# A change to a kernel

A Trainium2 kernel in Tile for eight cores. Each change is traced through the code before it is run; then its result is given, and at the end why.

## The inputs

From the reference program:

~~~python
D_MODEL = 1024
BATCH = 1
SEQ = 512
DEPTH = 2
GRID_W = 64
CTX_LEN = 256
EPS = 1e-6
D_LRU = 384
LRU_BLOCKS = 6
LRU_BLOCK_DIM = D_LRU // LRU_BLOCKS
LRU_CONV = 4
LRU_C = 8.0
MLA_HEADS = 6
MLA_NOPE = 64
MLA_ROPE = 32
MLA_V = 64
MLA_Q_RANK = 384
MLA_KV_RANK = 256
MLA_SCALE = (MLA_NOPE + MLA_ROPE) ** -0.5
ROPE_PAIRS = MLA_ROPE // 4
ROPE_THETA = 10000.0
ATTN_BLOCK = 128
D_HY = 256
HY_CONV = 3
HY_ORDER = 2
HY_BANDS = 8
HY_EMB = 1 + 2 * HY_BANDS
HY_FFN = 64
D_MIX = D_LRU + MLA_HEADS * MLA_V + D_HY
D_IN = 2 * D_LRU + MLA_Q_RANK + MLA_KV_RANK + MLA_ROPE + 3 * D_HY
IN_SPLITS = [D_LRU, 2 * D_LRU, 2 * D_LRU + MLA_Q_RANK,
             2 * D_LRU + MLA_Q_RANK + MLA_KV_RANK,
             2 * D_LRU + MLA_Q_RANK + MLA_KV_RANK + MLA_ROPE]
PEER_HEADS = 8
PEER_NKEYS = 128
PEER_EXPERTS = PEER_NKEYS * PEER_NKEYS
PEER_DQ = 256
PEER_TOPK = 16
PEER_BLOCK = 128
kernel_name = "hybrid_rglru_mla_hyena_peer_prefix_dit"
F32 = jnp.float32
~~~

The reference program's inputs, by name, type and shape, before any split over the cores:

~~~text
x: bfloat16 [1, 512, 1024]
c: bfloat16 [1, 1024]
ctx: bfloat16 [1, 256, 1024]
c_ctx: bfloat16 [1024]
w_mod: bfloat16 [2, 1024, 6144]
b_mod: bfloat16 [2, 6144]
norm1_g: bfloat16 [2, 1024]
norm2_g: bfloat16 [2, 1024]
w_in: bfloat16 [2, 1024, 2208]
w_out: bfloat16 [2, 1024, 1024]
lru_conv_w: bfloat16 [2, 4, 384]
lru_conv_b: bfloat16 [2, 384]
lru_wr: bfloat16 [2, 2, 6, 64, 64]
lru_br: bfloat16 [2, 2, 384]
lru_wi: bfloat16 [2, 2, 6, 64, 64]
lru_bi: bfloat16 [2, 2, 384]
lru_lambda: bfloat16 [2, 2, 384]
mla_q_norm_g: bfloat16 [2, 384]
mla_wqb: bfloat16 [2, 384, 576]
mla_kv_norm_g: bfloat16 [2, 256]
mla_wkvb: bfloat16 [2, 256, 768]
hy_conv_w: bfloat16 [2, 3, 768]
hy_conv_b: bfloat16 [2, 768]
hy_f_w1: bfloat16 [2, 17, 64]
hy_f_b1: bfloat16 [2, 64]
hy_f_w2: bfloat16 [2, 64, 64]
hy_f_b2: bfloat16 [2, 64]
hy_f_w3: bfloat16 [2, 64, 1024]
hy_f_freq: bfloat16 [2, 64]
hy_decay: bfloat16 [2, 4, 256]
hy_skip: bfloat16 [2, 2, 256]
peer_wq: bfloat16 [2, 1024, 2048]
peer_keys: bfloat16 [2, 2, 128, 128]
peer_u: bfloat16 [2, 16384, 1024]
peer_v: bfloat16 [2, 16384, 1024]
final_g: bfloat16 [1024]
~~~

## The kernel

This version passes the check below. Parts that the changes do not touch are left out, as marked.

~~~python
import math
import ml_dtypes
import numpy as np
import concourse.bass as bass
import concourse.tile as tile
from concourse import mybir
BF = mybir.dt.bfloat16
FH = mybir.dt.float16
F32 = mybir.dt.float32
U32 = mybir.dt.uint32
ALU = mybir.AluOpType
ACT = mybir.ActivationFunctionType
AX = mybir.AxisListType
GROUPS = [list(range(8))]
CORES = ("core_a", "core_b", "hbm")
EPS = 1e-6
MLA_SCALE = 96.0 ** -0.5
TWO_PI = 2.0 * math.pi
def dbg(name, ap):
    pass
def input_shard_spec():
    return {
        "x": (None, CORES, None),
        "ctx": (None, CORES, None),
        "w_mod": (None, None, CORES),
        "b_mod": (None, CORES),
        "peer_u": (None, CORES, None),
        "peer_v": (None, CORES, None),
    }
# ... lines 30 to 36 left out
    fwd = np.concatenate([re, im], axis=1)
# ... lines 38 to 43 left out
    fwd = fwd.reshape(4, 128, 1024).transpose(1, 0, 2).reshape(128, 4096)
    inv = inv.reshape(8, 128, 512).transpose(1, 0, 2).reshape(128, 4096)
    return fwd.astype(np.float16), inv.astype(np.float16)
def _zfeat():
    cols = []
    for L in (512, 256):
        t = np.arange(L, dtype=np.float32) / np.float32(L)
        bands = np.linspace(1e-4, 7, 8, dtype=np.float32)
        w = np.float32(2 * math.pi) * t[:, None] * bands[None, :]
        cols.append(np.concatenate([t[:, None], np.cos(w), np.sin(w)], axis=1).T)
    return np.concatenate(cols, axis=1).astype(np.float32)
def _trow():
    return np.concatenate([np.arange(L, dtype=np.float32) / L for L in (512, 256)])
def _rope():
    inv = 10000.0 ** (-np.arange(8, dtype=np.float32) / 8)
    out = np.zeros((8, 96, 2, 32), np.float32)
    out[:, :, 0, :] = 1.0
    for r in range(8):
        for j in range(64):
            ar, ac = r * inv, j * inv
            out[r, j, 0] = np.concatenate([np.cos(ar), np.cos(ar), np.cos(ac), np.cos(ac)])
            out[r, j, 1] = np.concatenate([-np.sin(ar), np.sin(ar), -np.sin(ac), np.sin(ac)])
    return out
def exchange(tc, items):
    nc = tc.nc
    with tc.collective(
        replica_groups=GROUPS, shared_outs=[o for o, _, _ in items], sems=1
    ) as cc:
        sem = cc.sems[0]
        inc = 0
        for out, in_, kind in items:
            if kind == "ag":
                inc += cc.remote_dma_broadcast_einops(
                    out, in_, remote_sem=sem, repeat="R p f -> S p R f"
                )
            else:
                inc += cc.remote_dma_broadcast_einops(
                    out, in_, remote_sem=sem, rearrange="R p S f -> S p R f"
                )
        cc.wait_inc(sem, inc, acquire=[o for o, _, _ in items])
CAND = [16 // (a + 1) for a in range(16)]
def kernel(tc, ins, outs):
    nc = tc.nc
    V, S, T, G = nc.vector, nc.scalar, nc.tensor, nc.gpsimd
    D = nc.sync
# ... lines 89 to 93 left out
    ):
        def keep(shape, dt, name):
            return kp.tile(shape, dt, name=name)
        def work(shape, dt, name, tag=None, bufs=1):
            return wp.tile(shape, dt, name=name, tag=tag or name, bufs=bufs)
        def sm(dt=F32, n=512):
            return pp.tile([128, n], dt, name="sm", tag="sm", bufs=4)
        def bg():
            return pp.tile([128, 2, 512], F32, name="bg", tag="bg", bufs=2)
# ... lines 103 to 115 left out
        c_iota = nc.inline_tensor(
            np.tile(np.arange(128), (128, 1)).astype(np.float16), name="c_iota"
# ... lines 118 to 124 left out
        c_code = nc.inline_tensor(np.tile(code, (128, 1)).astype(np.int32), name="c_code")
        cin = keep([128, 2, 8], BF, "cin")
        D.dma_start(out=cin[:, 0, :], in_=ins["c"][0, :].rearrange("(p k) -> p k", p=128))
        D.dma_start(out=cin[:, 1, :], in_=ins["c_ctx"][:].rearrange("(p k) -> p k", p=128))
        wmod = []
        wmod2 = work([128, 2, 8, 768], BF, "wmod2", tag="act")
# ... lines 131 to 136 left out
        S.dma_start(out=xin[0:64, :], in_=ins["x"][0])
        S.dma_start(out=xin[64:96, :], in_=ins["ctx"][0])
        idf = keep([128, 128], F32, "idf")
        S.dma_start(out=idf[:], in_=c_id[:])
        ident = keep([128, 128], BF, "ident")
        V.tensor_copy(out=ident[:], in_=idf[:])
        idh = keep([128, 128], FH, "idh")
        V.tensor_copy(out=idh[:], in_=idf[:])
        R = {}
# ... lines 146 to 149 left out
            def __init__(self, n, which):
                self.st = work([n, 128], BF, f"st{which}")
                V.memset(self.st[:], 0.0)
                self.n, self.which, self.row = n, which, 0
            def add(self, name, n, src, cols=128, at=0, advance=True, shape=None, eng=None):
                dst = self.st[self.row : self.row + n, at : at + cols]
                if shape is not None:
                    dst = dst.rearrange("r (a b) -> r a b", a=shape)
                (eng or D).dma_start(out=dst, in_=src)
                R[name] = (self.which, self.row)
                if advance:
                    self.row += n
            def done(self):
                assert self.row == self.n
                p = sm(BF, 1024)
                T.transpose(p[:, 0 : self.n], self.st[:], ident[0 : self.n, 0 : self.n])
                V.tensor_copy(out=vecs[self.which][:], in_=p[:, 0 : self.n])
        def vr(name, i, n):
            w, r = R[name]
            return vecs[w][:, r + i : r + i + n]
        def vc(name, i=0, p0=0, p1=128):
            w, r = R[name]
            return vecs[w][p0:p1, r + i : r + i + 1]
        def filter_vectors():
            rc = Rows(10, 2)
            rc.add("fb1", 2, ins["hy_f_b1"][:, :], cols=64, eng=G)
            rc.add("ffr", 2, ins["hy_f_freq"][:, :], cols=64, eng=G)
            rc.add("fb2", 2, ins["hy_f_b2"][:, :], cols=64, eng=G)
            rc.add("dec", 2, ins["hy_decay"][:, :, h32], shape=4)
            R["skip"] = (2, rc.row)
            D.dma_start(
                out=rc.st[rc.row : rc.row + 2, :].rearrange("r (o d c) -> r o d c", o=2, d=2)[:, :, 0, :],
                in_=ins["hy_skip"][:, :, h32],
            )
            rc.row += 2
            rc.done()
        def late_vectors():
            rb = Rows(40, 1)
            rb.add("fg", 8, ins["final_g"].rearrange("(j p) -> j p", p=128), eng=G)
            rb.add("qg", 6, ins["mla_q_norm_g"].rearrange("l (j p) -> (l j) p", p=128), eng=G)
            rb.add("kvg", 4, ins["mla_kv_norm_g"].rearrange("l (j p) -> (l j) p", p=128), eng=G)
            rb.add("lcw", 8, ins["lru_conv_w"][:, :, b64].rearrange("l j c -> (l j) c"), cols=64)
            rb.add("lcb", 2, ins["lru_conv_b"][:, b64], cols=64, advance=False)
            rb.add("lcb", 2, ins["lru_conv_b"][:, b64], cols=64, at=64)
            for nm, key in (("br", "lru_br"), ("bi", "lru_bi"), ("lam", "lru_lambda")):
                rb.add(nm, 2, ins[key][:, :, b64], shape=2)
            rb.add("hcw", 6, ins["hy_conv_w"].rearrange("l j (g c) -> (l j) g c", g=3)[:, :, h32], cols=96, shape=3)
            rb.done()
        ones = keep([128, 128], BF, "ones")
        V.memset(ones[:], 1.0)
        sel = keep([128, 128], FH, "sel")
        iota = keep([128, 128], FH, "iota")
        iox = keep([128, 128, 12], FH, "iox")
        codes = keep([128, 178], U32, "codes")
# ... lines 204 to 215 left out
        V.memset(lp[:], 0.0)
        kvTs = keep([128, 5, 96], BF, "kvTs")
        V.memset(kvTs[:], 0.0)
        V.memset(kvTs[96:97, 4, 0:64], -1e30)
        ra = Rows(44, 0)
        ra.add("b_mod", 12, ins["b_mod"].rearrange("l (j p) -> (l j) p", p=128), eng=S)
        ra.add("n1g", 16, ins["norm1_g"].rearrange("l (j p) -> (l j) p", p=128), eng=S)
        ra.add("n2g", 16, ins["norm2_g"].rearrange("l (j p) -> (l j) p", p=128), eng=S)
        ra.done()
        sil = keep([128, 4, 8], BF, "sil")
        cf = keep([128, 2, 8], F32, "cf")
        th0 = keep([128, 2, 8], F32, "th0")
        S.activation(th0[:], cin[:], ACT.Tanh, scale=0.5)
        V.scalar_tensor_tensor(out=cf[:], in0=th0[:], scalar=1.0, in1=cin[:], op0=ALU.add, op1=ALU.mult)
        V.tensor_scalar(out=cf[:], in0=cf[:], scalar1=0.5, scalar2=None, op0=ALU.mult)
        V.tensor_copy(out=sil[:, 0:2, :], in_=cf[:])
        V.tensor_tensor(out=sil[:, 2:4, :], in0=cf[:], in1=sil[:, 0:2, :], op=ALU.subtract)
        mods = {}
        def modulation(l):
            mp = sm()
            for j in range(6):
                for k in range(8):
                    T.matmul(mp[:, j * 4 : j * 4 + 4], wmod[l][:, k, j * 128 : (j + 1) * 128],
                             sil[:, :, k], start=(k == 0), stop=(k == 7))
            mpv = mp[:, 0:24].rearrange("p (j s r) -> p j s r", j=6, s=2)
            ml = keep([128, 6, 2], F32, f"ml{l}")
            V.tensor_tensor(
                out=ml[:], in0=mpv[:, :, 0, :],
                in1=vr("b_mod", 6 * l, 6).unsqueeze(2).to_broadcast([128, 6, 2]),
                op=ALU.add)
            V.tensor_tensor(out=ml[:], in0=ml[:], in1=mpv[:, :, 1, :], op=ALU.add)
            mg = keep([128, 8, 12], F32, f"mg{l}")
            exchange(tc, [(mg[:], ml[:].rearrange("p j r -> p (j r)"), "ag")])
            mv = mg[:].rearrange("p R (j r) -> p (R j) r", r=2)
            ac = keep([128, 2, 8, 2], F32, f"ac{l}")
            for n, (kind, gname) in enumerate(((1, "n1g"), (4, "n2g"))):
                gc = vr(gname, 8 * l, 8).unsqueeze(2).to_broadcast([128, 8, 2])
                V.scalar_tensor_tensor(out=ac[:, n], in0=mv[:, kind * 8 : kind * 8 + 8, :], scalar=1.0,
                                       in1=gc, op0=ALU.add, op1=ALU.mult)
            mods[l] = (mv, ac)
        def rsqrt_cols(out_ap, in_ap, scale):
            p = in_ap.shape[0]
            S.activation(out_ap, in_ap, ACT.Sqrt, scale=scale, bias=epsc[0:p, :])
            V.reciprocal(out=out_ap, in_=out_ap)
        def norm_mod(l, n, T_, name):
# ... lines 261 to 273 left out
            for a, b, ty in segs:
                A = ac[:, n, :, ty : ty + 1].to_broadcast([128, 8, b - a])
                B = mv[:, 24 * n : 24 * n + 8, ty : ty + 1].to_broadcast([128, 8, b - a])
# ... lines 277 to 279 left out
        def add_gated(l, kind, ps_ap, c0, c1, ta, tb):
            mv, _ = mods[l]
            for a, b, ty in ((0, 64, 0), (64, 96, 1)):
                a, b = max(a, ta), min(b, tb)
                if a >= b:
                    continue
                gt = mv[:, kind * 8 + c0 : kind * 8 + c1, ty : ty + 1].to_broadcast([128, c1 - c0, b - a])
                tmp = work([128, c1 - c0, b - a], F32, f"ag{ty}", tag=f"ag{ty}", bufs=2)
                V.tensor_tensor(out=tmp[:], in0=ps_ap[:, :, a - ta : b - ta], in1=gt, op=ALU.mult)
                V.tensor_tensor(out=xT[:, c0:c1, a:b], in0=xT[:, c0:c1, a:b], in1=tmp[:], op=ALU.add)
        def load_mla(l, W):
            w_in = ins["w_in"][l]
            wi3 = w_in.rearrange("(k p) n -> p k n", p=128)
            W["mla"] = []
            for n in range(2):
                wm = work([128, 4, 672], BF, f"w_mla{n}", tag=("gsA", "gsB")[n])
                D.dma_start(out=wm[:], in_=wi3[:, 4 * n : 4 * n + 4, 768:1440])
                W["mla"].append(wm)
        def load_own(l, W, dep=None):
            wi3 = ins["w_in"][l].rearrange("(k p) n -> p k n", p=128)
            W["own"] = work([128, 8, 224], BF, "w_own", tag="wqB")
            if dep is not None:
                hold(W["own"][0:1, 0, 0:224:32], dep)
            D.dma_start(out=W["own"][:, :, 0:64], in_=wi3[:, :, b64])
            D.dma_start(out=W["own"][:, :, 64:128], in_=wi3[:, :, bass.ds(blk * 64 + 384, 64)])
            for g in range(3):
                D.dma_start(out=W["own"][:, :, 128 + 32 * g : 160 + 32 * g],
                            in_=wi3[:, :, bass.ds(pid * 32 + 1440 + 256 * g, 32)])
        def load_q(l, W, dep=None):
# ... lines 309 to 317 left out
            for c in range(2):
                for hh in range(2):
                    tp = sm(BF, 1024)
                    for h3 in range(3):
                        h = hh * 3 + h3
                        T.transpose(tp[:, h3 * 128 : h3 * 128 + 128], W["kvb"][:, c, h * 128 : h * 128 + 128], ident[:])
                    for half in range(2):
                        V.tensor_copy(
                            out=W["kT"][64 * half : 64 * half + 64, hh * 3 : hh * 3 + 3, c * 128 : c * 128 + 128],
                            in_=tp[0:64, 0:384].rearrange("p (h c) -> p h c", h=3))
        def load_rest(l, W):
            W["g"] = work([64, 2, 2, 64], BF, "w_g")
            for n, key in enumerate(("lru_wr", "lru_wi")):
                D.dma_start(out=W["g"][:, n], in_=ins[key][l, :, bass.ds(blk, 1)].rearrange("d o i e -> i (d o) e"))
            W["hd"] = work([97, 3, 96], BF, "w_hd")
            V.memset(W["hd"][:], 0.0)
            D.dma_start(out=W["hd"][96:97, 1, :].rearrange("p (g c) -> p g c", g=3),
                        in_=ins["hy_conv_b"][l : l + 1].rearrange("o (g c) -> o g c", g=3)[:, :, h32])
            for j in range(3):
                V.tensor_scalar(out=W["hd"][0:96, j, :], in0=idf[0:96, 0:96], scalar1=vc("hcw", 3 * l + j, 0, 96),
                                scalar2=None, op0=ALU.mult)
            W["ld"] = work([64, 4, 128], BF, "w_ld")
            for j in range(4):
                for h in range(2):
                    V.tensor_scalar(out=W["ld"][:, j, 64 * h : 64 * h + 64], in0=idf[0:64, 0:64],
                                    scalar1=vc("lcw", 4 * l + j, 0, 64), scalar2=None, op0=ALU.mult)
            sp = work([128, 8], F32, "sp")
            lam = vc("lam", l)
            V.tensor_scalar(out=sp[:, 0:1], in0=lam, scalar1=-1.0, scalar2=0.0, op0=ALU.mult, op1=ALU.max)
            V.scalar_tensor_tensor(out=sp[:, 1:2], in0=sp[:, 0:1], scalar=2.0, in1=lam, op0=ALU.mult, op1=ALU.add)
            S.activation(sp[:, 1:2], sp[:, 1:2], ACT.Exp, scale=-1.0)
            V.tensor_scalar(out=sp[:, 2:3], in0=sp[:, 1:2], scalar1=1.0, scalar2=None, op0=ALU.add)
            S.activation(sp[:, 3:4], sp[:, 2:3], ACT.Ln)
            V.tensor_scalar(out=sp[:, 4:5], in0=sp[:, 2:3], scalar1=-1.0, scalar2=1e-30, op0=ALU.add, op1=ALU.max)
            V.reciprocal(out=sp[:, 4:5], in_=sp[:, 4:5])
            V.tensor_tensor(out=sp[:, 3:4], in0=sp[:, 3:4], in1=sp[:, 4:5], op=ALU.mult)
            V.tensor_tensor(out=sp[:, 3:4], in0=sp[:, 3:4], in1=sp[:, 1:2], op=ALU.mult)
            V.tensor_scalar(out=sp[:, 5:6], in0=sp[:, 1:2], scalar1=-0.5, scalar2=1.0, op0=ALU.mult, op1=ALU.add)
            V.tensor_tensor(out=sp[:, 5:6], in0=sp[:, 5:6], in1=sp[:, 1:2], op=ALU.mult)
            V.tensor_tensor(out=sp[:, 3:4], in0=sp[:, 3:4], in1=sp[:, 5:6], op=ALU.max)
            V.tensor_tensor(out=sp[:, 3:4], in0=sp[:, 3:4], in1=sp[:, 0:1], op=ALU.add)
            W["s"] = work([128, 4], F32, "w_s")
            V.tensor_scalar(out=W["s"][:, 0:1], in0=sp[:, 3:4], scalar1=-4.0, scalar2=None, op0=ALU.mult)
            V.tensor_scalar(out=W["s"][:, 1:2], in0=sp[:, 3:4], scalar1=-8.0, scalar2=None, op0=ALU.mult)
            V.tensor_scalar(out=W["s"][:, 2:3], in0=vc("br", l), scalar1=0.5, scalar2=None, op0=ALU.mult)
            V.tensor_scalar(out=W["s"][:, 3:4], in0=vc("bi", l), scalar1=0.5, scalar2=None, op0=ALU.mult)
        def load_wo(l, W):
            W["o"] = work([128, 11, 1024], BF, "w_o", tag="act")
            w_out = ins["w_out"][l]
            G.memset(W["o"][64:128, 6:8, :], 0.0)
            D.dma_start(out=W["o"][32:64, 0:8, :], in_=w_out[768:1024].rearrange("(s p) n -> p s n", p=32))
            D.dma_start(out=W["o"][64:128, 0:6, :], in_=w_out[0:384].rearrange("(s p) n -> p s n", p=64))
            D.dma_start(out=W["o"][0:32, 0:8, :], in_=w_out[768:1024].rearrange("(s p) n -> p s n", p=32))
            D.dma_start(out=W["o"][:, 8:11, :], in_=w_out[384:768].rearrange("(s p) n -> p s n", p=128))
        def load_dft(dep=None):
            fwd = work([128, 4, 1024], FH, "fwd", tag="A8")
            if dep is not None:
                hold(fwd[0:1, 0, 0:1], dep)
            D.dma_start(out=fwd[:].rearrange("p a b -> p (a b)"), in_=c_fwd[:])
            inv = work([128, 8, 512], FH, "inv", tag="B8")
            if dep is not None:
                hold(inv[0:1, 0, 0:1], dep)
            D.dma_start(out=inv[:].rearrange("p a b -> p (a b)"), in_=c_inv[:])
            return fwd, inv
        def sin_layer(l, ps, bias, nm):
            arg = work([64, 2, 384], F32, "sarg", tag="m3c")
            V.tensor_scalar(out=arg[:], in0=ps[0:64, :, 0:384], scalar1=bias, scalar2=vc("ffr", l, 0, 64),
                            op0=ALU.add, op1=ALU.mult)
            kk = work([64, 2, 384], F32, "skk", tag="m3d")
            MAGIC = 12582912.0
# ... lines 388 to 392 left out
            S.activation(hh[:], arg[:], ACT.Sin)
            return hh
        def filter_load(l):
            w1f = work([17, 64], BF, "hw1")
            G.dma_start(out=w1f[:], in_=ins["hy_f_w1"][l])
            w1 = work([17, 64], F32, "hw1f")
            V.tensor_copy(out=w1[:], in_=w1f[:])
            w2 = work([64, 64], BF, "hw2")
            G.dma_start(out=w2[:], in_=ins["hy_f_w2"][l])
            w3 = work([64, 4, 32], BF, "hw3")
            D.dma_start(out=w3[:], in_=ins["hy_f_w3"][l].rearrange("i (g c) -> i g c", g=4)[:, :, h32])
            z = work([17, 768], F32, "hz", tag="m3e")
            G.dma_start(out=z[:], in_=c_z[:])
            trow = work([128, 768], F32, "htr", tag="m3a")
            G.dma_start(out=trow[:], in_=c_t[0:1, :].partition_broadcast(128))
            return w1, w2, w3, z, trow
        def filter_taps(l, w1, w2, w3, z, trow):
            p1 = bg()
            for n in range(2):
                T.matmul(p1[0:64, n, 0:384], w1[:], z[:, n * 384 : n * 384 + 384], start=True, stop=True)
            h1 = sin_layer(l, p1, vc("fb1", l, 0, 64), "a")
            p2 = bg()
            for n in range(2):
                T.matmul(p2[0:64, n, 0:384], w2[:], h1[:, n, :], start=True, stop=True)
            h2 = sin_layer(l, p2, vc("fb2", l, 0, 64), "b")
            p3 = bg()
            for n in range(2):
                T.matmul(p3[:, n, 0:384], w3[:].rearrange("i g c -> i (g c)"), h2[:, n, :], start=True, stop=True)
            nd = work([128, 1], F32, "hnd")
            V.tensor_scalar(out=nd[:], in0=vc("dec", l), scalar1=-1.0, scalar2=None, op0=ALU.mult)
            kT = work([128, 768], F32, "hk", tag="m3b")
            S.activation(trow[:], trow[:], ACT.Exp, scale=nd[:])
            V.tensor_tensor(out=kT[:].rearrange("p (a b) -> p a b", a=2), in0=p3[:, :, 0:384],
                            in1=trow[:].rearrange("p (a b) -> p a b", a=2), op=ALU.mult)
            ss = work([128, 2], F32, "hss")
            for n, (a, b) in enumerate(((0, 512), (512, 768))):
                S.activation(trow[:, a:b], kT[:, a:b], ACT.Square, accum_out=ss[:, n : n + 1])
            rsqrt_cols(ss[:], ss[:], 1.0)
            kh = work([128, 768], FH, "hkh", tag="mjunk")
            for n, (a, b) in enumerate(((0, 512), (512, 768))):
                V.tensor_scalar(out=kT[:, a:b], in0=kT[:, a:b], scalar1=ss[:, n : n + 1], scalar2=None, op0=ALU.mult)
                for o in range(2):
                    V.memset(kT[64 * o + 32 : 64 * o + 64, a : a + 1], 0.0)
                V.tensor_tensor(out=kT[:, a : a + 1], in0=kT[:, a : a + 1], in1=vc("skip", l), op=ALU.add)
            V.tensor_copy(out=kh[:], in_=kT[:])
            return kh
        def hyena_spectra(l, kh, fwd):
            pm = work([128, 2, 6, 2, 32], FH, "hpm", tag="unB")
            for t2 in range(2):
                tp = sm(FH, 1024)
                for t in range(3):
                    tt = t2 * 3 + t
                    T.transpose(tp[:, t * 128 : t * 128 + 128], kh[:, tt * 128 : tt * 128 + 128], idh[:])
                kt = work([128, 3, 2, 2, 32], F32, "hkt", tag="unA")
                V.tensor_copy(out=kt[:].rearrange("p a b c d -> p (a b c d)"), in_=tp[:, 0:384])
                for n, op in enumerate((ALU.add, ALU.subtract)):
                    V.tensor_tensor(out=pm[:, n, t2 * 3 : t2 * 3 + 3], in0=kt[:, :, :, 0, :], in1=kt[:, :, :, 1, :], op=op)
            KA = work([128, 4, 2, 2, 32], F32, f"hKA{l}")
            KB = work([128, 4, 2, 2, 32], F32, f"hKB{l}")
            KN = work([1, 2, 2, 32], F32, f"hKN{l}")
            kp_ = bg()
            for half in range(2):
                for c in range(4):
                    o4 = kp_[:, half, c * 128 : c * 128 + 128].rearrange("p (s w) -> p s w", s=2)
                    for kk in range(4):
                        fc = fwd[:, kk, half * 512 + c * 128 : half * 512 + c * 128 + 128]
                        if kk < 2:
                            rhs = pm[:, half, kk : kk + 5 : 4].rearrange("p s o w -> p s (o w)")
                            T.matmul(o4, fc, rhs, start=(kk == 0), stop=False, skip_group_check=True)
                        else:
                            rhs = pm[:, half, kk].rearrange("p o w -> p (o w)")
                            T.matmul(o4[:, 0, :], fc, rhs, start=False, stop=(kk == 3), skip_group_check=True)
            nyq = sm()
            for kk in range(4):
                if kk < 2:
                    rhs = pm[:, 0, kk : kk + 5 : 4].rearrange("p s o w -> p s (o w)")
                    T.matmul(nyq[0:1, 0:128].rearrange("p (s w) -> p s w", s=2), fwd[:, kk, 512:513], rhs,
                             start=(kk == 0), stop=False, skip_group_check=True)
                else:
                    rhs = pm[:, 0, kk].rearrange("p o w -> p (o w)")
                    T.matmul(nyq[0:1, 0:64], fwd[:, kk, 512:513], rhs, start=False, stop=(kk == 3), skip_group_check=True)
            fl = "p c s o w -> p (c s o w)"
            sc = 1.0 / 32.0
            V.tensor_scalar(out=KA[:].rearrange(fl), in0=kp_[:, 0, :], scalar1=sc, scalar2=None, op0=ALU.mult)
            V.tensor_scalar(out=KB[:].rearrange(fl), in0=kp_[:, 1, :], scalar1=sc, scalar2=None, op0=ALU.mult)
            V.tensor_scalar(out=KN[:].rearrange("p s o w -> p (s o w)"), in0=nyq[0:1, 0:128], scalar1=sc, scalar2=None, op0=ALU.mult)
            V.memset(KB[0:1, 0:1].rearrange(fl), 0.0)
            return KA, KB, KN
        def lru_load(l, pl, need_ctx):
            S.activation(lp[:, 2:514], pl[0:64, 0, :], ACT.Copy)
            V.tensor_copy(out=lp[:, 517:773], in_=pl[0:64, 1, 0:256])
            gl = work([128, 768], F32, "gl", tag="m3a")
            S.activation(gl[64:128, 256:768], pl[64:128, 0, :], ACT.Gelu_apprx_tanh)
            if need_ctx:
                S.activation(gl[64:128, 0:256], pl[64:128, 1, 0:256], ACT.Gelu_apprx_tanh)
            return gl
        def lru_stage(l, W, gl, need_ctx):
            xcb = work([128, 768], FH, "xcb")
            for c0, n, src in ((256, 512, 0), (0, 256, 515)):
                cv = sm()
                for j in range(4):
                    T.matmul(cv[:, 0:n], W["ld"][:, j, :], lp[:, src + j : src + j + n], start=(j == 0), stop=(j == 3))
                V.tensor_scalar(out=xcb[:, c0 : c0 + n], in0=cv[:, 0:n], scalar1=vc("lcb", l), scalar2=None, op0=ALU.add)
            tg = []
            for n in range(2):
                tt = work([128, 768], F32, f"tg{n}", tag=("m3b", "m3c")[n])
                for hf in range(2):
                    gp = sm()
                    T.matmul(gp[:, 0:384], W["g"][:, n].rearrange("i d e -> i (d e)"),
                             xcb[0:64, hf * 384 : hf * 384 + 384], start=True, stop=True)
                    S.activation(tt[:, hf * 384 : hf * 384 + 384], gp[:, 0:384], ACT.Tanh, scale=0.5,
                                 bias=W["s"][:, 2 + n : 3 + n])
                tg.append(tt)
            tr, ti = tg
            V.scalar_tensor_tensor(out=ti[:], in0=ti[:], scalar=1.0, in1=xcb[:], op0=ALU.add, op1=ALU.mult)
            a = work([128, 768], F32, "la", tag="m3d")
            th = work([128, 768], F32, "lth", tag="m3e")
            S.activation(th[:], tr[:], ACT.Tanh, scale=W["s"][:, 0:1], bias=W["s"][:, 0:1])
            S.activation(a[:], tr[:], ACT.Exp, scale=W["s"][:, 0:1], bias=W["s"][:, 0:1])
            S.activation(tr[:], tr[:], ACT.Exp, scale=W["s"][:, 1:2], bias=W["s"][:, 1:2])
            V.scalar_tensor_tensor(out=th[:], in0=tr[:], scalar=1.0, in1=th[:], op0=ALU.add, op1=ALU.mult)
            S.activation(th[:], th[:], ACT.Sqrt, scale=-0.25)
            V.tensor_tensor(out=th[:], in0=th[:], in1=ti[:], op=ALU.mult)
            h = work([128, 768], FH, "lh")
            V.tensor_tensor_scan(out=h[0:64, :], data0=a[0:64, :], data1=th[0:64, :], initial=0.0, op0=ALU.mult, op1=ALU.add)
            V.tensor_tensor_scan(out=h[64:128, 255::-1], data0=a[64:128, 255::-1], data1=th[64:128, 255::-1],
                                 initial=0.0, op0=ALU.mult, op1=ALU.add)
            V.tensor_tensor_scan(out=h[64:128, 767:255:-1], data0=a[64:128, 767:255:-1], data1=th[64:128, 767:255:-1],
                                 initial=h[64:128, 0:1], op0=ALU.mult, op1=ALU.add)
            return h
        def lru_finish(h, gl, need_ctx):
            for c0, n, t0 in ((256, 512, 0), (0, 256, 64))[: 2 if need_ctx else 1]:
                hs = sm()
                T.matmul(hs[:, 0:n], sel[:], h[:, c0 : c0 + n], start=True, stop=True)
                V.tensor_tensor(out=yT[64:128, :, t0 : t0 + n // 8], in0=hs[64:128, 0:n].rearrange("p (s t) -> p s t", s=8),
                                in1=gl[64:128, c0 : c0 + n].rearrange("p (s t) -> p s t", s=8), op=ALU.mult)
        def hyena_load(ph, need_ctx):
            S.activation(hxp[0:96, 1:513], ph[0:96, 0, :], ACT.Copy)
            if need_ctx:
                V.tensor_copy(out=hxp[0:96, 515:771], in_=ph[0:96, 1, 0:256])
        def hyena_stage(l, W, KA, KB, KN, fwd, inv, need_ctx):
            NS = 2 if need_ctx else 1
# ... lines 535 to 546 left out
            def x2_part():
                for n, (w, src) in enumerate(((512, 0), (256, 514))[:NS]):
                    x2 = sm()
                    for j in range(3):
                        T.matmul(x2[32 * n : 32 * n + 32, 0:w], W["hd"][:, j, 64:96], hxp[:, src + j : src + j + w],
                                 start=(j == 0), stop=(j == 2))
                    S.activation(x2s[32 * n : 32 * n + 32, 0:w], x2[32 * n : 32 * n + 32, 0:w], ACT.Copy)
            W_ = 32 * NS
            def spectrum(zt, o):
# ... lines 556 to 566 left out
                Y = work([128, 8, NS, 32], FH, "sY")
# ... lines 568 to 602 left out
        def rope_apply(out_ap, x_ap, n, T_, nm):
            C = rope[0:T_, 0, :].unsqueeze(1).to_broadcast([T_, n, 32])
            t1 = work([96, n, 32], F32, f"rt{nm}")
            V.tensor_tensor(out=t1[0:T_], in0=x_ap, in1=C, op=ALU.mult)
            t2 = work([96, n, 2, 2, 8], F32, f"ru{nm}")
            xv = x_ap.rearrange("p n (a h d) -> p n a h d", a=2, h=2)
            Sv = rope[0:T_, 1, :].rearrange("p (a h d) -> p a h d", a=2, h=2)
            for ax in range(2):
                for hf in range(2):
                    V.tensor_tensor(out=t2[0:T_, :, ax, hf], in0=xv[:, :, ax, 1 - hf],
                                    in1=Sv[:, ax, hf].unsqueeze(1).to_broadcast([T_, n, 8]), op=ALU.mult)
            V.tensor_tensor(out=out_ap, in0=t1[0:T_], in1=t2[0:T_].rearrange("p n a h d -> p n (a h d)"), op=ALU.add)
        xT = keep([128, 8, 96], F32, "xT")
        xtp = sm(BF, 1024)
        for c in range(8):
            T.transpose(xtp[:, c * 96 : (c + 1) * 96], xin[:, c * 128 : (c + 1) * 128], ident[0:96, 0:96])
        V.tensor_copy(out=xT[:].rearrange("p c t -> p (c t)"), in_=xtp[:, 0:768])
        modulation(0)
        Wn = {}
        load_mla(0, Wn)
        def hold(tile_ap, dep_ap):
            V.tensor_copy(out=tile_ap, in_=dep_ap)
        for l in range(2):
            need_ctx = l == 0
            TO = 96 if need_ctx else 64
            W = Wn
            h = norm_mod(l, 0, 96, "n1")
            if l == 0:
# ... lines 631 to 636 left out
            hb = work([128, 2, 8, 96], BF, "hb")
            S.activation(hb[:, 0], h[:], ACT.Copy)
            V.tensor_tensor(out=hb[:, 1], in0=h[:], in1=hb[:, 0], op=ALU.subtract)
            hg = work([128, 8, 8, 96], FH, "hg")
            exchange(tc, [(hg[:].rearrange("p r c t -> p r (c t)"), hh[:].rearrange("p c t -> p (c t)"), "ag")])
            if l == 0:
                late_vectors()
                filter_vectors()
                fl0 = filter_load(0)
            up = bg()
            for n, (a, b) in enumerate(((0, 384), (384, 672))):
                for k in range(8):
                    for hl in range(2):
                        T.matmul(up[0:96, n, 0 : b - a], hb[:, hl, k, :], W["mla"][k // 4][:, k % 4, a:b],
                                 start=(k == 0 and hl == 0), stop=(k == 7 and hl == 1))
            ss = work([96, 2], F32, "mss")
            junk = work([96, 384], F32, "mjunk")
            S.activation(junk[:], up[0:96, 0, 0:384], ACT.Square, accum_out=ss[:, 0:1])
            S.activation(junk[:, 0:256], up[0:96, 1, 0:256], ACT.Square, accum_out=ss[:, 1:2])
            V.tensor_scalar(out=ss[:, 0:1], in0=ss[:, 0:1], scalar1=256.0 / 384.0, scalar2=None, op0=ALU.mult)
            rsqrt_cols(ss[:], ss[:], 1.0 / 256)
            if l == 0:
                fwd_n, inv_n = load_dft(ss[0:1, 0:1])
                G.dma_start(out=sel[:], in_=c_sel[:])
                G.dma_start(out=iota[:], in_=c_iota[:])
                hold(iox[0:1, 0, 0:1], ss[0:1, 0:1])
                G.dma_start(out=iox[:], in_=c_iox[:])
                G.dma_start(out=codes[:], in_=c_code[:].bitcast(U32))
            fwd, inv = fwd_n, inv_n
            ckn = work([96, 288], F32, "ckn")
            V.tensor_scalar(out=ckn[:, 0:256], in0=up[0:96, 1, 0:256], scalar1=ss[:, 1:2], scalar2=None, op0=ALU.mult)
            krr = work([96, 1, 32], F32, "krr")
            V.tensor_copy(out=krr[:, 0, :], in_=up[0:96, 1, 256:288])
            rope_apply(ckn[:, 256:288].unsqueeze(1), krr[:], 1, 96, "k")
            cn = work([96, 256], FH, "cn")
            V.tensor_copy(out=cn[:], in_=ckn[:, 0:256])
            cqn = work([96, 384], F32, "cqn", tag="sq")
            V.tensor_scalar(out=cqn[:], in0=up[0:96, 0, 0:384], scalar1=ss[:, 0:1], scalar2=None, op0=ALU.mult)
            tk = sm()
            for c in range(2):
                T.transpose(tk[:, c * 96 : c * 96 + 96], ckn[:, c * 128 : c * 128 + 128], idf[0:96, 0:96])
            T.transpose(tk[0:32, 192:288], ckn[:, 256:288], idf[0:96, 0:96])
            S.activation(kvTs[:, 0:2, :], tk[:, 0:192].rearrange("p (c t) -> p c t", c=2), ACT.Copy)
            V.tensor_tensor(out=kvTs[:, 2:4, :], in0=tk[:, 0:192].rearrange("p (c t) -> p c t", c=2),
                            in1=kvTs[:, 0:2, :], op=ALU.subtract)
            S.activation(kvTs[0:32, 4, :], tk[0:32, 192:288], ACT.Copy)
            S.activation(kvTs[32:64, 4, :], tk[0:32, 192:288], ACT.Copy)
            V.tensor_tensor(out=kvTs[64:96, 4, :], in0=tk[0:32, 192:288], in1=kvTs[0:32, 4, :], op=ALU.subtract)
            kvT = work([128, 8, 5, 96], BF, "kvT", tag="D8")
            kvn = work([96, 8, 256], FH, "kvn", tag="gsB")
            exchange(tc, [
                (kvT[:].rearrange("p r c t -> p r (c t)"), kvTs[:].rearrange("p c t -> p (c t)"), "ag"),
                (kvn[:], cn[:], "ag"),
            ])
            if l == 0:
                kh0 = filter_taps(0, *fl0)
            tq = sm()
            for c in range(3):
                T.transpose(tq[:, c * 96 : c * 96 + 96], cqn[:, c * 128 : c * 128 + 128], idf[0:96, 0:96])
            cqT = work([128, 2, 3, 96], BF, "cqT")
            for c in range(3):
                S.activation(cqT[:, 0, c], tq[:, c * 96 : c * 96 + 96], ACT.Copy, scale=vc("qg", 3 * l + c))
                V.scalar_tensor_tensor(out=cqT[:, 1, c], in0=tq[:, c * 96 : c * 96 + 96], scalar=vc("qg", 3 * l + c),
                                       in1=cqT[:, 0, c], op0=ALU.mult, op1=ALU.subtract)
            qp = bg()
            for n in range(2):
                for k in range(3):
# ... lines 704 to 706 left out
            qf = work([96, 6, 96], F32, "qf")
            S.activation(qf[0:TO].rearrange("p (n h) d -> p n (h d)", n=2), qp[0:TO, :, 0:288], ACT.Copy)
            pj = []
            for a, b in ((0, 128), (128, 224)):
# ... lines 711 to 729 left out
            for n in range(2):
# ... lines 731 to 736 left out
                V.tensor_tensor(out=qnT[64:128, hs, 0:TO], in0=tv[0:64], in1=qnT[0:64, hs, 0:TO], op=ALU.subtract)
                S.activation(qrT[64:96, hs, 0:TO], tv[64:96], ACT.Copy)
                S.activation(qrT[0:32, hs, 0:TO], tv[64:96], ACT.Copy)
                V.tensor_tensor(out=qrT[32:64, hs, 0:TO], in0=tv[64:96], in1=qrT[64:96, hs, 0:TO], op=ALU.subtract)
            qaT = work([128, 2, 2, 6, 96], BF, "qaT", tag="gsA")
            for c in range(2):
                qa = bg()
                for h6 in range(6):
                    T.matmul(qa[:, h6 // 3, (h6 % 3) * 96 : (h6 % 3) * 96 + TO], W["kT"][:, h6, c * 128 : c * 128 + 128],
                             qnT[:, h6, 0:TO], start=True, stop=True)
                for n in range(2):
                    qv = qa[:, n, 0:288].rearrange("p (h t) -> p h t", h=3)[:, :, 0:TO]
                    hs = slice(n * 3, n * 3 + 3)
                    S.activation(qaT[:, 0, c, hs, 0:TO], qv, ACT.Copy, scale=vc("kvg", 2 * l + c))
                    V.scalar_tensor_tensor(out=qaT[:, 1, c, hs, 0:TO], in0=qv, scalar=vc("kvg", 2 * l + c),
                                           in1=qaT[:, 0, c, hs, 0:TO], op0=ALU.mult, op1=ALU.subtract)
            if l == 0:
                load_rest(0, W)
            hl_ = lru_stage(l, W, gl, need_ctx)
            if l == 0:
                spectra = [hyena_spectra(0, kh0, fwd)]
            PT = work([96, 8, 6, 96], FH, "PT", tag="C9")
            def head(h6):
                sp_ = bg()
                for hf in range(2):
                    rs = slice(hf * 4, hf * 4 + 4)
                    o = sp_[0:TO, hf, 0:384].rearrange("p (r t) -> p r t", r=4)
                    first = True
                    for c in range(2):
                        for qi, ki in ((0, 0), (1, 0), (0, 2)):
                            T.matmul(o, qaT[:, qi, c, h6, 0:TO], kvT[:, rs, ki + c, :], start=first, stop=False)
                            first = False
                    T.matmul(o, qrT[:, h6, 0:TO], kvT[0:97, rs, 4, :], start=False, stop=True)
                mx = work([96, 3], F32, "mx", bufs=2)
                V.tensor_reduce(out=mx[0:TO, 0:1], in_=sp_[0:TO, :, 0:384], axis=AX.XY, op=ALU.max)
                V.tensor_scalar(out=mx[0:TO, 0:1], in0=mx[0:TO, 0:1], scalar1=-MLA_SCALE, scalar2=None, op0=ALU.mult)
                Ph = work([96, 768], FH, "Ph", bufs=2)
                S.activation(Ph[0:TO].rearrange("p (a b) -> p a b", a=2), sp_[0:TO, :, 0:384], ACT.Exp, scale=MLA_SCALE, bias=mx[0:TO, 0:1], accum_out=mx[0:TO, 1:2])
                V.reciprocal(out=mx[0:TO, 2:3], in_=mx[0:TO, 1:2])
                V.tensor_scalar(out=Ph[0:TO], in0=Ph[0:TO], scalar1=mx[0:TO, 2:3], scalar2=None, op0=ALU.mult)
                tp = sm(FH, 1024)
                for r in range(8):
                    T.transpose(tp[0:96, r * 96 : r * 96 + TO], Ph[0:TO, r * 96 : r * 96 + 96], idh[0:TO, 0:TO])
                V.tensor_copy(out=PT[:, :, h6, 0:TO], in_=tp[0:96, 0:768].rearrange("p (r t) -> p r t", r=8)[:, :, 0:TO])
            hy = hyena_stage(l, W, *spectra[l], fwd, inv, need_ctx)
            next(hy)
            head(0)
            next(hy)
            head(1)
            next(hy)
            head(2)
            for _ in hy:
                pass
            lru_finish(hl_, gl, need_ctx)
            yG = work([128, 8, 96], FH, "yG")
            exchange(tc, [(yG[:], yT[:], "a2a")])
            load_wo(l, W)
            for h6 in range(3, 6):
                head(h6)
            if l == 0:
                D.dma_start(out=wmod2[:, 1], in_=ins["w_mod"][1].rearrange("(p k) n -> p k n", p=128))
                modulation(1)
            olT = work([128, 2, 6, 96], FH, "olT", tag="qf")
            for c in range(2):
                op_ = bg()
                for n in range(2):
                    o = op_[:, n, 0:288].rearrange("p (h t) -> p h t", h=3)[:, :, 0:TO]
                    for r in range(8):
                        T.matmul(o, kvn[:, r, c * 128 : c * 128 + 128], PT[:, r, n * 3 : n * 3 + 3, 0:TO], start=(r == 0), stop=(r == 7))
                    S.activation(olT[:, c, n * 3 : n * 3 + 3, 0:TO], o, ACT.Copy, scale=vc("kvg", 2 * l + c))
            ybT = work([128, 3, 96], FH, "ybT")
            yp = sm()
            for h6 in range(6):
                o = yp[64 * (h6 % 2) : 64 * (h6 % 2) + 64, (h6 // 2) * 96 : (h6 // 2) * 96 + TO]
                for c in range(2):
                    T.matmul(o, W["kvb"][:, c, h6 * 128 + 64 : h6 * 128 + 128], olT[:, c, h6, 0:TO], start=(c == 0), stop=(c == 1))
            V.tensor_copy(out=ybT[:, :, 0:TO], in_=yp[:, 0:288].rearrange("p (h t) -> p h t", h=3)[:, :, 0:TO])
            dbg(f"ybT{l}", ybT[:, :, 0:TO])
            wqs = []
            wq3 = ins["peer_wq"][l].rearrange("(k p) n -> p k n", p=128)
            for n in range(2):
                w2_ = work([128, 8, 512], BF, "wq2", tag="vt", bufs=2)
                D.dma_start(out=w2_[:], in_=wq3[:, :, n * 512 : n * 512 + 512])
                wqs += [w2_[:, :, 0:256], w2_[:, :, 256:512]]
            for h8 in range(4, 8):
                w1_ = work([128, 8, 256], BF, "wq", tag=("wqA", "wqB", "wqC")[h8 % 3])
                D.dma_start(out=w1_[:], in_=wq3[:, :, h8 * 256 : h8 * 256 + 256])
                wqs.append(w1_[:])
            xo = bg()
            for c in range(8):
                o = xo[:, c // 4, (c % 4) * 96 : (c % 4) * 96 + TO]
# ... lines 828 to 835 left out
            h2h = work([128, 8, TO], FH, "hh")
            V.tensor_copy(out=h2h[:], in_=h[:])
            h2g = work([128, 8, 8, TO], FH, "hg")
            exchange(tc, [(h2g[:].rearrange("p r c t -> p r (c t)"), h2h[:].rearrange("p c t -> p (c t)"), "ag")])
            kyT = work([128, 2, 128], BF, "kyT")
            kyn = work([128, 2, 128], BF, "kyn")
            D.dma_start(out=kyn[:], in_=ins["peer_keys"][l].rearrange("h k d -> k h d"))
            tp = sm(BF, 1024)
            for n in range(2):
                T.transpose(tp[:, n * 128 : n * 128 + 128], kyn[:, n, :], ident[:])
            V.tensor_copy(out=kyT[:].rearrange("p a b -> p (a b)"), in_=tp[:, 0:256])
            NH = 4 * TO
            act = work([128, 16, 8, TO], FH, "act")
            u_next = [0]
            u_ready = {}
            def u_prep(i):
                un = work([128, 1024], BF, "un", tag=("unA", "unB")[i % 2])
                D.dma_start(out=un[:], in_=ins["peer_u"][l, i * 128 : i * 128 + 128, :])
                tpu = sm(BF, 1024)
                for k in range(8):
                    T.transpose(tpu[:, k * 128 : k * 128 + 128], un[:, k * 128 : k * 128 + 128], ident[:])
                uT_ = work([128, 8, 128], BF, "uTt", tag=("uA", "uB")[i % 2])
                S.activation(uT_[:].rearrange("p k e -> p (k e)"), tpu[:], ACT.Copy)
                u_ready[i] = uT_
            def u_steps(count):
# ... lines 861 to 956 left out
            TQ = TO // 4
            Gr = []
            for qd in range(4):
                gsn = work([128, 8, 16, TQ], FH, "gsn", tag=("gsA", "gsB")[qd % 2])
                gsv = gsn[:].rearrange("p s i t -> p (s i) t")
                CH = 12 if TQ == 24 else 8
# ... lines 963 to 968 left out
                    def row(n):
                        return igT[:, n, t0 : t0 + CH].unsqueeze(1).to_broadcast([128, 128, CH])
# ... lines 971 to 985 left out
            def gate(qd):
                for i0 in (0, 8):
                    aq = act[:, i0 : i0 + 8, :, qd * TQ : qd * TQ + TQ].rearrange("p i r t -> p r i t")
                    V.tensor_tensor(out=aq, in0=aq, in1=Gr[qd][:, :, i0 : i0 + 8], op=ALU.mult)
            for qd in range(4):
                gate(qd)
            TH = TO // 2
            pending = []
            popr = work([128, 4, 1536], FH, "popr", tag="hg")
            def reduce_piece():
                cs, t0, t1, pr = pending.pop(0)
                n, w = len(cs), t1 - t0
                rp = sm()
                for r in range(8):
                    T.matmul(rp[:, 0 : n * w], idh[:], pr[:, r].rearrange("p c t -> p (c t)"), start=(r == 0), stop=(r == 7))
                add_gated(l, 5, rp[:, 0 : n * w].rearrange("p (c t) -> p c t", c=n), cs[0], cs[0] + n, t0, t1)
# ... lines 1002 to 1047 left out
        D.dma_start(out=out[0].rearrange("(r t) d -> t r d", r=8), in_=fg[:])
~~~

## The check

Each version is built for the chip and then run in the instruction-level simulator with its race detector on. The run must end, and the outputs must be finite and agree with the reference within bounds. A version can fail by a data race, a semaphore race, a deadlock, NaN or inf, wrong values, a read of memory that it has not written, or a refusal by the build. The simulator fills memory that was never written with NaN and refuses most reads of bytes that still belong to an earlier tile. Tile gives a tile its slot at its first write; tiles of one tag take their slots in the order in which the code first writes them, while other ready work may be reordered; a deadlock over slots is found when the kernel is built.

## Change 1, to the kernel above

~~~diff
--- before.py
+++ after.py
@@ -222,6 +222,8 @@
         ra.add("n1g", 16, ins["norm1_g"].rearrange("l (j p) -> (l j) p", p=128), eng=S)
         ra.add("n2g", 16, ins["norm2_g"].rearrange("l (j p) -> (l j) p", p=128), eng=S)
         ra.done()
+        def hold(tile_ap, dep_ap):
+            V.tensor_copy(out=tile_ap, in_=dep_ap)
         sil = keep([128, 4, 8], BF, "sil")
         cf = keep([128, 2, 8], F32, "cf")
         th0 = keep([128, 2, 8], F32, "th0")
@@ -330,16 +332,16 @@
             for n, key in enumerate(("lru_wr", "lru_wi")):
                 D.dma_start(out=W["g"][:, n], in_=ins[key][l, :, bass.ds(blk, 1)].rearrange("d o i e -> i (d o) e"))
             W["hd"] = work([97, 3, 96], BF, "w_hd")
-            V.memset(W["hd"][:], 0.0)
+            G.memset(W["hd"][:], 0.0)
             D.dma_start(out=W["hd"][96:97, 1, :].rearrange("p (g c) -> p g c", g=3),
                         in_=ins["hy_conv_b"][l : l + 1].rearrange("o (g c) -> o g c", g=3)[:, :, h32])
             for j in range(3):
-                V.tensor_scalar(out=W["hd"][0:96, j, :], in0=idf[0:96, 0:96], scalar1=vc("hcw", 3 * l + j, 0, 96),
+                G.tensor_scalar(out=W["hd"][0:96, j, :], in0=idf[0:96, 0:96], scalar1=vc("hcw", 3 * l + j, 0, 96),
                                 scalar2=None, op0=ALU.mult)
             W["ld"] = work([64, 4, 128], BF, "w_ld")
             for j in range(4):
                 for h in range(2):
-                    V.tensor_scalar(out=W["ld"][:, j, 64 * h : 64 * h + 64], in0=idf[0:64, 0:64],
+                    G.tensor_scalar(out=W["ld"][:, j, 64 * h : 64 * h + 64], in0=idf[0:64, 0:64],
                                     scalar1=vc("lcw", 4 * l + j, 0, 64), scalar2=None, op0=ALU.mult)
             sp = work([128, 8], F32, "sp")
             lam = vc("lam", l)
@@ -396,7 +398,7 @@
             w1f = work([17, 64], BF, "hw1")
             G.dma_start(out=w1f[:], in_=ins["hy_f_w1"][l])
             w1 = work([17, 64], F32, "hw1f")
-            V.tensor_copy(out=w1[:], in_=w1f[:])
+            G.tensor_copy(out=w1[:], in_=w1f[:])
             w2 = work([64, 64], BF, "hw2")
             G.dma_start(out=w2[:], in_=ins["hy_f_w2"][l])
             w3 = work([64, 4, 32], BF, "hw3")
@@ -450,10 +452,10 @@
             KA = work([128, 4, 2, 2, 32], F32, f"hKA{l}")
             KB = work([128, 4, 2, 2, 32], F32, f"hKB{l}")
             KN = work([1, 2, 2, 32], F32, f"hKN{l}")
-            kp_ = bg()
+            kp_ = [sm(), sm()]
             for half in range(2):
                 for c in range(4):
-                    o4 = kp_[:, half, c * 128 : c * 128 + 128].rearrange("p (s w) -> p s w", s=2)
+                    o4 = kp_[half][:, c * 128 : c * 128 + 128].rearrange("p (s w) -> p s w", s=2)
                     for kk in range(4):
                         fc = fwd[:, kk, half * 512 + c * 128 : half * 512 + c * 128 + 128]
                         if kk < 2:
@@ -473,8 +475,8 @@
                     T.matmul(nyq[0:1, 0:64], fwd[:, kk, 512:513], rhs, start=False, stop=(kk == 3), skip_group_check=True)
             fl = "p c s o w -> p (c s o w)"
             sc = 1.0 / 32.0
-            V.tensor_scalar(out=KA[:].rearrange(fl), in0=kp_[:, 0, :], scalar1=sc, scalar2=None, op0=ALU.mult)
-            V.tensor_scalar(out=KB[:].rearrange(fl), in0=kp_[:, 1, :], scalar1=sc, scalar2=None, op0=ALU.mult)
+            V.tensor_scalar(out=KA[:].rearrange(fl), in0=kp_[0][:, :], scalar1=sc, scalar2=None, op0=ALU.mult)
+            V.tensor_scalar(out=KB[:].rearrange(fl), in0=kp_[1][:, :], scalar1=sc, scalar2=None, op0=ALU.mult)
             V.tensor_scalar(out=KN[:].rearrange("p s o w -> p (s o w)"), in0=nyq[0:1, 0:128], scalar1=sc, scalar2=None, op0=ALU.mult)
             V.memset(KB[0:1, 0:1].rearrange(fl), 0.0)
             return KA, KB, KN
@@ -617,11 +619,12 @@
         for c in range(8):
             T.transpose(xtp[:, c * 96 : (c + 1) * 96], xin[:, c * 128 : (c + 1) * 128], ident[0:96, 0:96])
         V.tensor_copy(out=xT[:].rearrange("p c t -> p (c t)"), in_=xtp[:, 0:768])
+        filter_vectors()
+        fl0 = filter_load(0)
         modulation(0)
         Wn = {}
         load_mla(0, Wn)
-        def hold(tile_ap, dep_ap):
-            V.tensor_copy(out=tile_ap, in_=dep_ap)
+        kh0 = filter_taps(0, *fl0)
         for l in range(2):
             need_ctx = l == 0
             TO = 96 if need_ctx else 64
@@ -641,8 +644,6 @@
             exchange(tc, [(hg[:].rearrange("p r c t -> p r (c t)"), hh[:].rearrange("p c t -> p (c t)"), "ag")])
             if l == 0:
                 late_vectors()
-                filter_vectors()
-                fl0 = filter_load(0)
             up = bg()
             for n, (a, b) in enumerate(((0, 384), (384, 672))):
                 for k in range(8):
@@ -657,10 +658,13 @@
             rsqrt_cols(ss[:], ss[:], 1.0 / 256)
             if l == 0:
                 fwd_n, inv_n = load_dft(ss[0:1, 0:1])
+                hold(sel[0:1, 0:1], ss[0:1, 0:1])
                 G.dma_start(out=sel[:], in_=c_sel[:])
+                hold(iota[0:1, 0:1], ss[0:1, 0:1])
                 G.dma_start(out=iota[:], in_=c_iota[:])
                 hold(iox[0:1, 0, 0:1], ss[0:1, 0:1])
                 G.dma_start(out=iox[:], in_=c_iox[:])
+                hold(codes[0:1, 0:1], ss[0:1, 0:1])
                 G.dma_start(out=codes[:], in_=c_code[:].bitcast(U32))
             fwd, inv = fwd_n, inv_n
             ckn = work([96, 288], F32, "ckn")
@@ -689,7 +693,8 @@
                 (kvn[:], cn[:], "ag"),
             ])
             if l == 0:
-                kh0 = filter_taps(0, *fl0)
+                hold(wmod2[0:1, 1, 0, 0:1], kvTs[0:1, 0, 0:1])
+                D.dma_start(out=wmod2[:, 1], in_=ins["w_mod"][1].rearrange("(p k) n -> p k n", p=128))
             tq = sm()
             for c in range(3):
                 T.transpose(tq[:, c * 96 : c * 96 + 96], cqn[:, c * 128 : c * 128 + 128], idf[0:96, 0:96])
@@ -750,11 +755,6 @@
                     S.activation(qaT[:, 0, c, hs, 0:TO], qv, ACT.Copy, scale=vc("kvg", 2 * l + c))
                     V.scalar_tensor_tensor(out=qaT[:, 1, c, hs, 0:TO], in0=qv, scalar=vc("kvg", 2 * l + c),
                                            in1=qaT[:, 0, c, hs, 0:TO], op0=ALU.mult, op1=ALU.subtract)
-            if l == 0:
-                load_rest(0, W)
-            hl_ = lru_stage(l, W, gl, need_ctx)
-            if l == 0:
-                spectra = [hyena_spectra(0, kh0, fwd)]
             PT = work([96, 8, 6, 96], FH, "PT", tag="C9")
             def head(h6):
                 sp_ = bg()
@@ -777,25 +777,30 @@
                 tp = sm(FH, 1024)
                 for r in range(8):
                     T.transpose(tp[0:96, r * 96 : r * 96 + TO], Ph[0:TO, r * 96 : r * 96 + 96], idh[0:TO, 0:TO])
-                V.tensor_copy(out=PT[:, :, h6, 0:TO], in_=tp[0:96, 0:768].rearrange("p (r t) -> p r t", r=8)[:, :, 0:TO])
+                S.activation(PT[:, :, h6, 0:TO], tp[0:96, 0:768].rearrange("p (r t) -> p r t", r=8)[:, :, 0:TO], ACT.Copy)
+            if l == 0:
+                load_rest(0, W)
+            head(0)
+            hl_ = lru_stage(l, W, gl, need_ctx)
+            head(1)
+            if l == 0:
+                spectra = [hyena_spectra(0, kh0, fwd)]
             hy = hyena_stage(l, W, *spectra[l], fwd, inv, need_ctx)
             next(hy)
-            head(0)
+            head(2)
             next(hy)
-            head(1)
+            head(3)
             next(hy)
-            head(2)
             for _ in hy:
                 pass
             lru_finish(hl_, gl, need_ctx)
             yG = work([128, 8, 96], FH, "yG")
             exchange(tc, [(yG[:], yT[:], "a2a")])
+            if l == 0:
+                modulation(1)
             load_wo(l, W)
-            for h6 in range(3, 6):
+            for h6 in range(4, 6):
                 head(h6)
-            if l == 0:
-                D.dma_start(out=wmod2[:, 1], in_=ins["w_mod"][1].rearrange("(p k) n -> p k n", p=128))
-                modulation(1)
             olT = work([128, 2, 6, 96], FH, "olT", tag="qf")
             for c in range(2):
                 op_ = bg()
@@ -816,6 +821,7 @@
             wq3 = ins["peer_wq"][l].rearrange("(k p) n -> p k n", p=128)
             for n in range(2):
                 w2_ = work([128, 8, 512], BF, "wq2", tag="vt", bufs=2)
+                hold(w2_[0:1, 0, 0:1], qaT[0:1, 0, 0, 0, 0:1])
                 D.dma_start(out=w2_[:], in_=wq3[:, :, n * 512 : n * 512 + 512])
                 wqs += [w2_[:, :, 0:256], w2_[:, :, 256:512]]
             for h8 in range(4, 8):
@@ -839,6 +845,7 @@
             exchange(tc, [(h2g[:].rearrange("p r c t -> p r (c t)"), h2h[:].rearrange("p c t -> p (c t)"), "ag")])
             kyT = work([128, 2, 128], BF, "kyT")
             kyn = work([128, 2, 128], BF, "kyn")
+            hold(kyn[0:1, 0, 0:1], qaT[0:1, 0, 0, 0, 0:1])
             D.dma_start(out=kyn[:], in_=ins["peer_keys"][l].rearrange("h k d -> k h d"))
             tp = sm(BF, 1024)
             for n in range(2):
~~~

### Trace

1. The hunks in order.
 - `hold` is defined earlier, before `sil`.
 - `load_rest`: the memset and the `tensor_scalar`s that build `W["hd"]` and `W["ld"]` go from V to G.
 - `filter_load`: the copy `w1f` to `w1` goes from V to G.
 - `hyena_spectra`: `kp_` changes from one `bg` tile to two `sm` tiles, and the two readers follow.
 - `filter_vectors`, `filter_load(0)` and `filter_taps(0)` move in front of the layer loop, around `modulation(0)` and `load_mla`.
 - New holds on `sel`, `iota` and `codes`, with source `ss[0:1, 0:1]`.
 - The `wmod2[:, 1]` load moves up, behind a hold with source `kvTs`.
 - `load_rest`, `lru_stage` and `hyena_spectra` move below `head`. Heads 0 to 3 are redistributed, and `PT` is now written by S.
 - `modulation(1)` moves in front of `load_wo`.
 - Holds are added on `w2_` (tag `vt`) and `kyn`.

2. `hold`. Its first use is `load_dft(ss[0:1, 0:1])` inside the loop, and the other calls are in closures run from the loop. The earlier definition reaches all of them.

3. G operands. `idf`, `W["hd"]`, `W["ld"]`, `w1f` and `w1` are `keep` or `work` tiles; the pools' creation is left out. The scalar comes from `vecs`, which `Rows.done` fills from a PSUM tile by a copy on V. The Trainium skill's PSUM page bars GpSimd from PSUM. The PSUM tiles in sight come from `sm` and `bg`, and no G operand here does. `W["hd"]` is cleared before its DMA into row 96 and before rows 0 to 95 are written. These are overlapping writes to one tile, which Tile orders.

4. `kp_`. Each half is `[128, 512]` F32, which is 2048 bytes and one bank. Chunk c writes columns c*128 to c*128+127, so c = 0, 1 and 3 give 0–127, 128–255 and 384–511. The readers take `kp_[0][:, :]` and `kp_[1][:, :]`, 512 columns each, which matches 4*2*2*32 = 512 of `KA`. Live `sm` tiles there are two halves and `nyq`, three of four slots; the earlier `tp` tiles end with the copies into `kt`. In each o4 the start matmul at kk = 0 covers all 128 columns. A later chunk's start clears the bank's written bits, but an earlier chunk's group has already finished. The pattern within a bank equals that of the former half of `bg`. Closed.

5. The moved filter work, names first. `filter_vectors` fills `vecs[2]` and `R["fb1"]`, `ffr`, `fb2`, `dec`, `skip`. It is called before `filter_taps` reads them through `vc`. `filter_load` returns five tiles in the order `filter_taps` takes. The bodies use `h32`, `c_z`, `c_t` and `idh`; where `h32`, `c_z` and `c_t` are set is left out.

6. The moved filter work, tags. `trow` takes m3a, `kT` m3b, `sarg` m3c, `skk` m3d, `z` m3e. All have their last reads inside `filter_taps`, before `gl`, `tg`, `la` and `lth` need those tags. Another tile is `kh = work([128, 768], FH, "hkh", tag="mjunk")`. `work` has `bufs=1` by default, so the tag has one slot. The tile is returned as `kh0`, and its last readers are `T.transpose(tp[...], kh[:, tt * 128 : ...], idh[:])` for tt = 0 to 5 in `hyena_spectra`, well inside layer 0.

7. Who else holds `mjunk`? `junk = work([96, 384], F32, "mjunk")` has no tag argument, so `tag or name` gives `mjunk`. Both tiles are 1536 bytes and share the one slot. In the code before, `junk` of layer 0 was written first and released by the two Square activations; `kh0` followed. Now `kh0` is written in front of the loop, and `junk` of layer 0 is the next writer. First writes of one tag follow the code's order, so `junk` cannot take the slot until `kh0` is released after the transposes.

8. Does that wait close a cycle, or can the transposes run ahead? They read only `kh` and `idh`, so their operands alone do not need `junk`. Their destination is `tp = sm(FH, 1024)`, tag `sm` with four slots, whose first writes keep code order too. Several `sm` tiles precede it in layer 0. One is `tk = sm()`, first written by `T.transpose(tk[:, c * 96 : ...], ckn[...], ...)`.

9. The chain from `tk` back: `ckn[:, 0:256]` is made by `V.tensor_scalar(... scalar1=ss[:, 1:2] ...)`. `ss[:, 1:2]` is written by `S.activation(junk[:, 0:256], ..., accum_out=ss[:, 1:2])`, then passes through `rsqrt_cols`. That activation writes `junk`. So `tk` waits for `junk`; `junk` waits for the slot of `kh0`; the slot waits for the transposes in `hyena_spectra`; those wait for `tp`, which may only be first written after `tk`. The cycle is closed: `junk` → `kh0` release → `tp` → `tk` → `ckn` → `ss` → `junk`.

10. Could reordering of other ready work escape it? Every edge is either a data dependency, a slot with one buffer, or first-write order within a tag. A second route confirms it: `head(0)` and `head(1)` now stand before `hyena_spectra`, and each writes an `sm` tile from `Ph`, which comes from `qaT` and `kvT`. `kvT` is gathered from `kvTs`, which is made from `tk`. No freedom of priority breaks any of these.

11. Remaining places, briefly. `wmod2[:, 1]` is loaded before `modulation(1)`, and `W["o"]` of tag `act` now follows that reader, which is a looser order than before. The hold writes element (0, 1, 0, 0), and the DMA then overwrites it. The holds on `sel`, `iota` and `codes` write one element each, which the full DMA then replaces; the readers come after the DMA. `kyn` and `w2_` take their sources from `qaT` (tag `gsA`), whose next holder `gsn` comes later. `spectra` is still assigned before `hyena_stage(l, W, *spectra[l], ...)`. S reading a PSUM `tp` and writing the SBUF tile `PT` is a legal pair. Generator steps: three `next` calls and the drain loop are kept; the body of `hyena_stage` is partly left out.

12. Weighing. The moves to G, the two-bank `kp_`, the holds and the `wmod2` move show no fault in the printed lines. The early `filter_taps` leaves `kh0` in the single `mjunk` slot while layer 0 needs it for `junk`, and the release of `kh0` lies behind work that needs `junk`. This is certain on every schedule, and is met when slots are assigned at build time, before any value is computed. The forecast is a deadlock over slots.

Verdict before the run: it deadlocks (chance of passing: 4 in 100).

### Result

The version deadlocked.

~~~text
concourse.bass_interp.DeadlockException: Deadlock detected!
Tile w_o_1110 (needed by I-1111, InstMemset from kernel.py::369) is waiting for a slot of tag 'act' of pool 'work' (bufs=1); all of that tag's slots are held by wmod2_108.
Tile w_hd_2816 (needed by I-2817, InstMemset from kernel.py::335) is waiting for a slot of tag 'w_hd' (without tag= or offset=, a tile's tag is its name) of pool 'work' (bufs=1); all of that tag's slots are held by w_hd_604.
Tile qrT_3157 (needed by I-3158, InstMemset from kernel.py::733) is waiting for a slot of tag 'qrT' (without tag= or offset=, a tile's tag is its name) of pool 'work' (bufs=1); all of that tag's slots are held by qrT_556.
Tile wq_1240 (needed by I-1241, InstDMACopy from kernel.py::829) is waiting for a slot of tag 'wqB' of pool 'work' (bufs=1); all of that tag's slots are held by w_own_326.
Tile wq_1244 (needed by I-1245, InstDMACopy from kernel.py::829) is waiting for a slot of tag 'wqA' of pool 'work' (bufs=1); all of that tag's slots are held by w_qb_333.
Tile w_kvb_2786 (needed by I-2787, InstDMACopy from kernel.py::318) is waiting for a slot of tag 'w_kvb' (without tag= or offset=, a tile's tag is its name) of pool 'work' (bufs=1); all of that tag's slots are held by w_kvb_336.
Tile mjunk_424 (needed by I-425, InstActivation from kernel.py::655) is waiting for a slot of tag 'mjunk' (without tag= or offset=, a tile's tag is its name) of pool 'work' (bufs=1); all of that tag's slots are held by hkh_296.
Tile wq_1242 (needed by I-1243, InstDMACopy from kernel.py::829) is waiting for a slot of tag 'wqC' of pool 'work' (bufs=1); all of that tag's slots are held by w_kT_339.
Tile w_ld_2822 (needed by I-2823, InstTensorScalarPtr from kernel.py::344) is waiting for a slot of tag 'w_ld' (without tag= or offset=, a tile's tag is its name) of pool 'work' (bufs=1); all of that tag's slots are held by w_ld_610.
[cut]
~~~

## Trying a fix

Steps 7 to 9 found it: mjunk_424, the junk tile of the Square at line 655, waits for the one slot held by hkh_296, which is kh0. The message is cut. The repair houses kh0 elsewhere; yG has equal bytes and is first written after the transposes.

~~~diff
--- before.py
+++ after.py
@@ -431,5 +431,5 @@
                 S.activation(trow[:, a:b], kT[:, a:b], ACT.Square, accum_out=ss[:, n : n + 1])
             rsqrt_cols(ss[:], ss[:], 1.0)
-            kh = work([128, 768], FH, "hkh", tag="mjunk")
+            kh = work([128, 768], FH, "hkh", tag="yG")
             for n, (a, b) in enumerate(((0, 512), (512, 768))):
                 V.tensor_scalar(out=kT[:, a:b], in0=kT[:, a:b], scalar1=ss[:, n : n + 1], scalar2=None, op0=ALU.mult)
~~~

junk no longer waits for kh0, so ss, ckn, tk and the later transposes can proceed. kh0 and yG are both 1536 bytes per partition, so the tag does not grow, and the layer 0 exchange into yG follows hyena_spectra. The risks are the layer 1 filter calls, likely in left-out lines, another holder of C9 now that PT is written earlier, and a fault beyond the first stall. The printed orders favour a pass. Chance of passing: 79 in 100.

The patched version passed the check.

The run confirms that the patch cures the fault for the check; the patched version was not run on a chip. `kh0` stays early, and no part of the change is given up. In layer 0 the `yG` slot adds little order, as the exchange into it is traced after `hyena_spectra`; the filter calls of layer 1, whose `kh` now shares that slot too, stand in left-out lines. The forecast's mention of layer 1 filter calls and another holder of C9 is a guess at left-out lines; the pass shows no failure there.

## Why change 1 failed

One slot per tag and first writes in code order decide the case. The first comes from the default `bufs=1` of `work`, where a tile without a tag takes its name as one; the second is stated with the check. Before the change, `junk` of layer 0 was written first and released by its two Square activations before `filter_taps` wrote `kh0`, so no wait led back to it.

On a chip. The build stops while the instructions are being ordered, so no program exists and nothing reaches a chip.

The trace in hindsight. Steps 6 to 9 decided it: the default single slot, the shared name `mjunk`, and the chain from `junk` through `ss`, `ckn` and `tk` back to the transposes.

Step 2 is false in "the other calls are in closures run from the loop": the holds on `sel`, `iota`, `iox`, `codes`, `wmod2`, `w2_` and `kyn` are called directly in the loop body. Its "first use" is also not supported: `load_own` can call `hold` through `dep`, its call is left out, and the message numbers `w_own_326` before `mjunk_424`, so that call comes before `load_dft`. The conclusion stands for every printed call, and the patched version builds with the others.

Step 5 wrongly lists `idh` among the names the moved bodies use: no printed line of `filter_vectors`, `filter_load` or `filter_taps` reads it, and `Rows.done` uses `ident`. The conclusion does not depend on it.

Step 11 is imprecise in "which is a looser order than before": `W["o"]` shares the single slot of tag `act` with `wmod2`, so in both versions its first write waits for `modulation(1)`. Formerly `load_wo` preceded the `wmod2[:, 1]` load and `modulation(1)` in code; the new order puts the last reader first.

Doubts about the G operands, the two-bank `kp_`, the early filter loads and the holds are settled for the check by the patched version, which keeps them all. Step 5 left `h32`, `c_z` and `c_t` open, and step 11 the body of `hyena_stage`.

To carry over. When a producer is moved ahead of other work, list every tile of the tag its long-lived result uses, names used as default tags included, and check that no tile first written between the new place and the result's last reader shares that single slot while that reader depends on it, be it by data or through the first-write order of another tag.
